# A change to a kernel

A Trainium2 kernel in raw Bass. Each change is traced through the code before it is run; then its result is given, and at the end why.

## The inputs

From the reference program:

~~~python
D_MODEL = 1024
BATCH = 1
SEQ = 256
DEPTH = 2
RMS_EPS = 1e-6
L2_EPS = 1e-6
NEG_INF = -1e30
DN_HEADS = 4
DN_HEAD_DIM = 128
DN_WIDTH = DN_HEADS * DN_HEAD_DIM
DN_CONV = 4
DN_CHUNK = 64
SC_GROUPS = 4
SC_WIDTH = SC_GROUPS * 128
SC_CONV = 3
SWA_Q_HEADS = 16
SWA_KV_HEADS = 2
SWA_HEAD_DIM = 64
SWA_WINDOW = 128
SWA_BLOCK = 128
FFN_DIM = 3584
N_EXPERTS = 8
TOP_K = 2
EXPERT_DIM = 3584
EVEN_IN_SIZES = (DN_WIDTH, DN_WIDTH, DN_WIDTH,
                 DN_WIDTH,
                 DN_HEADS, DN_HEADS,
                 SC_WIDTH, SC_WIDTH, SC_WIDTH)
EVEN_IN = sum(EVEN_IN_SIZES)
EVEN_MIX = DN_WIDTH + SC_WIDTH
ODD_IN_SIZES = (SWA_Q_HEADS * SWA_HEAD_DIM, SWA_KV_HEADS * SWA_HEAD_DIM, SWA_KV_HEADS * SWA_HEAD_DIM)
ODD_IN = sum(ODD_IN_SIZES)
ODD_MIX = SWA_Q_HEADS * SWA_HEAD_DIM
kernel_name = "hybrid_deltanet_shortconv_swa_moe"
_drawn_inputs = setup_inputs
def setup_inputs(seed: int = 0) -> dict:
    key = jax.random.key(seed)
    ks = iter(jax.random.split(key, 32))
    f32 = jnp.float32
    ne = (DEPTH + 1) // 2
    no = DEPTH // 2
    def dense(shape, fan_in):
        return jax.random.normal(next(ks), shape, f32) * (fan_in ** -0.5)
    def gain(shape):
        return 1.0 + 0.05 * jax.random.normal(next(ks), shape, f32)
    x = jax.random.normal(next(ks), (BATCH, SEQ, D_MODEL), f32)
    a_init = jax.random.uniform(next(ks), (ne, DN_HEADS), f32, 1.0, 16.0)
    dt = jnp.exp(jax.random.uniform(next(ks), (ne, DN_HEADS), f32,
                                    float(np.log(1e-3)), float(np.log(1e-1))))
    return {
        "x": x,
        "ev_norm1": gain((ne, D_MODEL)),
        "ev_w_in": dense((ne, D_MODEL, EVEN_IN), D_MODEL),
        "ev_conv_qkv": dense((ne, DN_CONV, 3 * DN_WIDTH), DN_CONV),
        "ev_a_log": jnp.log(a_init),
        "ev_dt_bias": dt + jnp.log(-jnp.expm1(-dt)),
        "ev_o_norm": gain((ne, DN_HEAD_DIM)),
        "ev_conv_sc": dense((ne, SC_CONV, SC_WIDTH), SC_CONV),
        "ev_w_out": dense((ne, EVEN_MIX, D_MODEL), EVEN_MIX),
        "ev_norm2": gain((ne, D_MODEL)),
        "ev_ffn_w1": dense((ne, D_MODEL, FFN_DIM), D_MODEL),
        "ev_ffn_w3": dense((ne, D_MODEL, FFN_DIM), D_MODEL),
        "ev_ffn_w2": dense((ne, FFN_DIM, D_MODEL), FFN_DIM),
        "od_norm1": gain((no, D_MODEL)),
        "od_w_in": dense((no, D_MODEL, ODD_IN), D_MODEL),
        "od_q_norm": gain((no, SWA_HEAD_DIM)),
        "od_k_norm": gain((no, SWA_HEAD_DIM)),
        "od_sinks": 0.5 * jax.random.normal(next(ks), (no, SWA_Q_HEADS), f32),
        "od_w_out": dense((no, ODD_MIX, D_MODEL), ODD_MIX),
        "od_norm2": gain((no, D_MODEL)),
        "od_router": dense((no, D_MODEL, N_EXPERTS), D_MODEL),
        "od_moe_w1": dense((no, N_EXPERTS, D_MODEL, EXPERT_DIM), D_MODEL),
        "od_moe_w3": dense((no, N_EXPERTS, D_MODEL, EXPERT_DIM), D_MODEL),
        "od_moe_w2": dense((no, N_EXPERTS, EXPERT_DIM, D_MODEL), EXPERT_DIM),
    }
def setup_inputs(seed=0):
    import zlib
    import numpy as np
    out = dict(_drawn_inputs(seed))
    spreads = {}
    factors = {'od_q_norm': 2.837, 'od_k_norm': 2.747, 'od_sinks': 16.594}
    for name, (base, spread) in spreads.items():
        noise = np.random.default_rng([zlib.crc32(name.encode()), seed]).standard_normal(out[name].shape)
        drawn = base * np.exp(spread * noise) if base else spread * noise
        out[name] = __import__('jax').numpy.asarray(drawn.astype(out[name].dtype))
    for name, factor in factors.items():
        out[name] = (out[name] * factor).astype(out[name].dtype)
    return out
~~~

## The kernel

This version passes the check below. Parts that the changes do not touch are left out, as marked.

~~~python
from contextlib import ExitStack
import numpy as np
import concourse.bass as bass
from concourse import mybir
F32 = mybir.dt.float32
F32R = mybir.dt.float32r
I32 = mybir.dt.int32
U32 = mybir.dt.uint32
ALU = mybir.AluOpType
ACT = mybir.ActivationFunctionType
AX = mybir.AxisListType
P = 128
D = 1024
T = 256
TT = T // P
KD = D // P
H = 4
GW = 512
F = 3584
# ... lines 20 to 22 left out
CAP = 3 * P // 4
# ... lines 24 to 26 left out
UNIT = KD * GW
HALF = UNIT // 2
NS = 3
# ... lines 30 to 36 left out
U_ROUTER = U_OUT1 + 2
U_MOE = U_ROUTER + 1
NB = 8
SB = 2
SBW = F // SB
STRIPS = 4
SW = P // STRIPS
SG = CAP // SW
SN = SBW // STRIPS
YN = D // STRIPS
SC = SBW // P
# ... lines 48 to 50 left out
RAW_USES = U_MOE // NS
EVEN_COL = {U_Q: 0, U_K: 512, U_V: 1024, U_Z: 1536, U_BG: 2056, U_CG: 2568, U_XIN: 3080}
C_ID, C_UI, C_US, C_ONE, C_IOTA, C_TOK, C_MAIN = 0, 128, 256, 384, 512, 640, 642
# ... lines 54 to 76 left out
def build_program(nc, a, out):
    with ExitStack() as ctx:
        def sb(name, shape, dt=F32):
            return ctx.enter_context(nc.sbuf_tensor(name, shape, dt))
        def sem(names):
            return [ctx.enter_context(nc.semaphore(n)) for n in names.split()]
        raw = [sb(f"raw{s}", [P, UNIT]) for s in range(NS)]
        whi, wlo, wide = [], [], []
# ... lines 85 to 89 left out
        hThi = sb("hThi", [P, KD, T], F32R)
        hTlo = sb("hTlo", [P, KD, T], F32R)
# ... lines 92 to 101 left out
        ident, upper, strict, ones, iota = (cst[:, c:c + P] for c in (C_ID, C_UI, C_US, C_ONE, C_IOTA))
# ... lines 103 to 110 left out
        def ar(at, *shape):
            return view(arena, at, *shape)
# ... lines 113 to 118 left out
        xn = ar(0, TT, D)
# ... lines 120 to 159 left out
        xg, ys = ar(0, D), ar(D, D)
        xghi, xglo = hThi[:, :, 0:CAP], hTlo[:, :, 0:CAP]
        ss, rs = sm(0, TT), sm(2, TT)
# ... lines 163 to 175 left out
        ps = [ctx.enter_context(nc.psum_tensor(f"ps{n}", [P, GW], F32)) for n in range(8)]
# ... lines 177 to 179 left out
        def by_slot(t):
            return t[:, 0:4 * CAP].rearrange("p (c i) -> p c i", i=CAP)
        def pairs(t):
            return t[:, :].rearrange("p (k t) -> p k t", k=2)
        raw_full = sem("raw_full0 raw_full1 raw_full2")
        hi_ready, lo_ready, unit_used = sem("hi_ready lo_ready unit_used")
# ... lines 186 to 190 left out
        rs_ready, gains_in = sem("rs_ready gains_in")
# ... lines 192 to 213 left out
        def split_hi(act, u, s, n, size=UNIT, halves=(0, 1)):
# ... lines 215 to 217 left out
            for h in halves:
                part = slice(h * size // 2, (h + 1) * size // 2)
                act.copy(whi[s][:, part], raw[s][:, part]).then_inc(hi_ready, 1)
        def split_lo(dve, u, s, size=UNIT, halves=(0, 1)):
            for h in halves:
                part = slice(h * size // 2, (h + 1) * size // 2)
# ... lines 224 to 230 left out
        def product(pe, to, lhi, llo, rhi, rlo, first, last):
            pe.matmul(to, lhi, rhi, start=first, stop=False)
            pe.matmul(to, lhi, rlo, start=False, stop=False)
            return pe.matmul(to, llo, rhi, start=False, stop=last)
        def tokens_by_columns(pe, u, to, tile, n=GW, s=None, left=None, fresh=None):
# ... lines 236 to 311 left out
        def column_block(w, c0, n=GW):
# ... lines 313 to 326 left out
        def first_loads(sp, u0, w1, w3, order=(0, 1, 2)):
# ... lines 328 to 339 left out
        def act_silu(act, tiles, u, g):
# ... lines 341 to 344 left out
            for t in range(tiles):
                act.activation(sil[rows, t, :], H1[t][rows, :], ACT.Silu,
                               scale=1.0 if tiles == 1 else rs[:, t:t + 1]).then_inc(sil_ready, 1)
        def act_aT(act, g, at=0):
# ... lines 349 to 359 left out
        def dve_aT(dve, g, at=0):
# ... lines 361 to 365 left out
        def pe_turn(pe, g, at=0):
# ... lines 367 to 370 left out
        def down(pe, to, s, half, first, last, at=0):
# ... lines 372 to 387 left out
        PROJ = [ps[4:6], ps[6:8], ps[0:2]]
# ... lines 389 to 393 left out
        BANKS = [0, 1, 0, 1, 0, 1, 2]
        PAIR = [slice(0, 2), slice(2, 4)]
        NAT = [4, 5, 2, 3]
# ... lines 397 to 414 left out
        def even_scalar(act):
# ... lines 416 to 431 left out
            def take(n, dst):
                act.wait_ge(unit_used, n + 1)
                for b in range(2):
                    act.copy(dst[:, PAIR[b], :], pairs(PROJ[BANKS[n]][b])).then_inc(proj_taken, 1)
# ... lines 436 to 441 left out
            for n in range(3):
                take(n, conv_in[n][:, :, 3:3 + T])
                act.wait_ge(proj_taken, 2 * n + 2)
                for c in range(H):
                    act.activation((Q, K, V)[n][:, c, :], conv_in[n][:, c, 0:T], ACT.Copy,
                                   scale=convw[:, H * n + c, 0:1]).then_inc(tap_ready, 1)
# ... lines 448 to 468 left out
            for b in range(2):
                act.wait_ge((z_half, unit_used)[b], (1, 7)[b])
                act.activation(zs[:, PAIR[b], :], pairs(PROJ[2][b]), ACT.Silu).then_inc(proj_taken, 1)
            for t, b in BLOCKS:
                act.wait_ge(tri_init, 2 * t + b + 1)
                act.copy(TB[t][:, 0, PAIR[b]], pair_of(ps[4 + 2 * t + b])).then_inc(T_ready, 1)
            for n in range(1, LEVELS):
                for t, b in BLOCKS:
                    act.wait_ge(m1_ps, 4 * (n - 1) + 2 * t + b + 1)
                    act.copy(M1[t][:, PAIR[b]], pair_of(ps[2 * t + b])).then_inc(m1_ready, 1)
                if n in (1, 2):
                    half = PAIR[n - 1]
                    act.copy(hThi[:, 4:8][:, half], ysc[:, half]).then_inc(mix_hi, 1)
            low, high = HALVES
            for t in range(TT):
                act.wait_ge(x_ps, t + 1)
                act.copy(Xoff[t][high], four(ps[t])[high]).then_inc(x_ready, 1)
            for t in range(TT):
# ... lines 487 to 490 left out
                act.activation(Bm[t][low, :, high], four(ps[4 + t])[low], ACT.Copy, scale=-1.0).then_inc(B_last, 1)
            act.wait_ge(u_ps, 1)
            act.copy(Vn[:, 0], heads(ps[0])).then_inc(u_ready, 1)
            act.wait_ge(u_ps, 3)
            act.copy(wT, heads(ps[2])).then_inc(u_ready, 1)
            act.wait_ge(s1_ps, 1)
            act.copy(S1, heads(ps[7])).then_inc(s1_ready, 1)
# ... lines 498 to 502 left out
            for t in range(TT):
                tok = slice(t * P, t * P + P)
                act.wait_ge(mix_ready, t + 1)
                act.copy(hThi[:, 0:4, tok], Q[:, :, tok]).then_inc(mix_hi, 1)
# ... lines 507 to 516 left out
        def even_vector(dve):
# ... lines 518 to 525 left out
            dve.tensor_tensor(wablo[:, :], wab, wabhi[:, :].bitcast(F32), ALU.subtract).then_inc(wab_lo, 1)
# ... lines 527 to 529 left out
            for n, part in enumerate(QUARTERS):
                dve.wait_ge(*((q_hi, n + 1) if n < 3 else (hi_ready, 2)))
                dve.tensor_tensor(wlo[U_Q][:, part], raw[U_Q][:, part], whi[U_Q][:, part].bitcast(F32),
                                  ALU.subtract).then_inc(*((q_lo, 1) if n < 3 else (lo_ready, 2)))
# ... lines 534 to 590 left out
            dve.wait_ge(unit_used, 5)
# ... lines 592 to 620 left out
            dve.wait_ge(unit_used, 6)
# ... lines 622 to 628 left out
            for n, (dst, scale) in enumerate(((KN[:, 0], kd), (KN[:, 1], kg), (Vn[:, 0], beta[:, 0, :]),
                                              (Vn[:, 1], beta[:, 1, :]))):
                dve.wait_ge(nat_ps, n + 1)
                dve.tensor_tensor(dst, heads(ps[NAT[n]]), along(scale, P), ALU.mult).then_inc(nat_ready, 1)
# ... lines 633 to 640 left out
            for t in range(TT):
                dve.wait_ge(kk_ps, 2 * t + 1)
                kk = heads(ps[NAT[2 * t]])
                for s in HALVES:
                    dve.tensor_tensor(Adiag[t][s], kk[s, :, s], Achunk[s, t, :, s], ALU.mult).then_inc(dve_step, 1)
# ... lines 646 to 650 left out
                dve.tensor_tensor(TB[t][:, 1], over_heads(eye64), Aoff[t], ALU.subtract).then_inc(B_ready, 2)
# ... lines 652 to 659 left out
            for n in range(1, LEVELS):
# ... lines 661 to 665 left out
                if n in (2, 3):
                    half = PAIR[n - 2]
                    dve.wait_ge(mix_hi, n - 1)
                    dve.tensor_tensor(hTlo[:, 4:8][:, half], ysc[:, half], hThi[:, 4:8][:, half].bitcast(F32),
                                      ALU.subtract).then_inc(mix_lo, 1)
                for t in range(TT):
# ... lines 672 to 676 left out
                    dve.tensor_tensor(x, x, four(ps[4 + 2 * t])[rows], ALU.subtract).then_inc(T_ready, 2)
                    dve.wait_ge(B_ready, j)
                    x = TB[t][:, 1]
                    dve.tensor_tensor(x, x, four(ps[5 + 2 * t]), ALU.subtract).then_inc(B_ready, 2)
# ... lines 681 to 685 left out
            dve.tensor_tensor(Vn[:, 1], Vn[:, 1], heads(ps[5]), ALU.subtract).then_inc(vnew_ready, 1)
# ... lines 687 to 701 left out
            for t in range(TT):
                tok = slice(t * P, t * P + P)
                dve.wait_ge(mix_hi, 3 + t)
                dve.tensor_tensor(hTlo[:, 0:4, tok], Q[:, :, tok], hThi[:, 0:4, tok].bitcast(F32),
                                  ALU.subtract).then_inc(mix_lo, 1)
# ... lines 707 to 709 left out
            for n in range(4):
# ... lines 711 to 715 left out
                dve.wait_ge((out_ps, unit_used)[t], (h + 1, U_OUT0 + h + 1)[t])
                x = xres[:, t, h * GW:h * GW + GW]
                dve.tensor_tensor(x, x, OUT0[h][t][:, :], ALU.add).then_inc(out_added, 1)
        def even_tensor(pe):
# ... lines 720 to 733 left out
            def project(n, cs=range(H)):
# ... lines 735 to 738 left out
                for c in cs:
                    ch = slice(c * P, c * P + P)
                    to = pairs(PROJ[BANKS[n]][c // 2])[:, c % 2, :]
# ... lines 742 to 748 left out
                if H - 1 in cs:
                    ins.then_inc(unit_used, 1)
# ... lines 751 to 757 left out
            def project_first():
# ... lines 759 to 767 left out
                ins.then_inc(unit_used, 1)
# ... lines 769 to 806 left out
            for n in range(4):
                pe.wait_ge(nat_ready, n + 1)
                t = n // 2
                tok = slice(t * P, t * P + P)
# ... lines 811 to 816 left out
            def project_out(h, t, ks):
                s, tok = (U_OUT0 + h) % NS, slice(t * P, t * P + P)
# ... lines 819 to 912 left out
            for h in range(2):
                for t in range(TT):
                    ins = project_out(h, t, range(H))
                    ins.then_inc(*((delta_done, 1) if (h, t) == (1, 1) else ((out_ps, unit_used)[t], 1)))
            pe_turn_x(pe, 1, 0)
            project_out(1, 1, range(H, KD)).then_inc(unit_used, 1)
# ... lines 919 to 931 left out
        def dense_scalar(act):
# ... lines 933 to 935 left out
            act.wait_ge(rs_ready, 1)
            split_hi(act, u0 + 2, 2, n0)
            act_silu(act, TT, u0, 0)
            def turned(i, banks=H1):
                for t in range(TT):
                    act.wait_ge(aT_ps, 2 * i + t + 1)
                    if t and not (isinstance(i, int) and i == 0):
                        act.wait_ge(unit_used, down_unit(i - 1) + 1)
                    act.copy(aThi[:, t], heads(banks[t])).then_inc(aThi_ready, 1)
# ... lines 945 to 961 left out
        def dense_vector(dve):
# ... lines 963 to 966 left out
            def add_y(n):
# ... lines 968 to 970 left out
                else:
                    dve.wait_ge(unit_used, down_unit(NF - 1) + 1)
                x = xres[:, t, h * GW:h * GW + GW]
                dve.tensor_tensor(x, x, y_of(t, h), ALU.add).then_inc(y_added, 1)
            def turned(i, banks=H1):
                for t in range(TT):
                    dve.wait_ge(aThi_ready, 2 * i + t + 1)
                    dve.tensor_tensor(aTlo[:, t], heads(banks[t]), aThi[:, t].bitcast(F32),
                                      ALU.subtract).then_inc(aTlo_ready, 1)
# ... lines 980 to 1000 left out
        def dense_tensor(pe):
            def up(u, s, to, free=None):
# ... lines 1003 to 1006 left out
                ins.then_inc(unit_used, 1)
            def up_first(t, ks):
                wh, wl = band(whi[0], KD, GW), band(wlo[0], KD, GW)
                tok = slice(t * P, t * P + P)
# ... lines 1011 to 1036 left out
            up_first(1, high).then_inc(unit_used, 1)
            up(u0 + 1, 1, H3)
            def step(i, first=False):
# ... lines 1040 to 1052 left out
                ins.then_inc(unit_used, 1)
# ... lines 1054 to 1057 left out
            for n, (t, h) in enumerate(YQ):
                ins = down_part(NF - 1, 2, t, h, False, True)
                ins.then_inc(y_done if n < 3 else unit_used, 1)
                if n == 2:
                    pe_turn_x(pe, 2, 0)
        (qkv_ps, qkv_taken, h_sq, h_ms, h_rt, k_ready, qT_ps, qT_ready, kT_ready, sc_ps, neg_max,
         p_ready, pT_ps, pT_ready, pT_late, av_ps, es_in, es_exp, recip_ready, recip_ps, recip_taken, ao_ready, aoT_hi, aoT_lo, mask_ready) = sem(
# ... lines 1065 to 1070 stand in the diff
        QBANK = [7, 6, 0, 1]
        BLOCK = [(0, 0), (1, 0), (0, 1), (1, 1)]
        def group(j):
            t, b = BLOCK[j // 2]
# ... lines 1075 to 1080 left out
        def ao(m):
            t, b = BLOCK[m]
            return qkv[:, t, b * GW:b * GW + GW].rearrange("p (c i) -> p c i", c=4)
        def ao_place(m):
            t, b = BLOCK[m]
            return slice(4 * b, 4 * b + 4), slice(t * P, t * P + P)
# ... lines 1087 to 1094 left out
        def odd_scalar(act):
# ... lines 1096 to 1100 left out
            act.wait_ge(rs_ready, 2)
            def take_turned(b):
                act.wait_ge(qT_ps, b + 2)
                act.activation(qT[:, 2 * b:2 * b + 2, :], pairs(ps[QBANK[b]]), ACT.Copy, scale=qgain).then_inc(qT_ready, 1)
            act.wait_ge(mask_in, 16)
            act.copy(mask_r, masks).then_inc(mask_ready, 1)
            act.copy(ident_r, ident).then_inc(mask_ready, 1)
            act.activation(zero_r, ident, ACT.Copy, scale=0.0).then_inc(mask_ready, 1)
            def head_root(c):
                hs = GROUPS[c][2]
                act.wait_ge(h_ms, c + 1)
                act.activation(hrs[:, :, hs], hss[:, :, hs], ACT.Sqrt, scale=float(HD) if c else 1.0).then_inc(h_rt, 1)
            late = U_OUT1 + 1
            def exps(j, four=range(4)):
# ... lines 1115 to 1119 left out
                for h in four:
                    hh = 4 * g + h
                    at, to = (h // 2) * keys, place(h) * keys
                    act.activation(prob[j % 2][:, to:to + keys], ps[2 * (j % 2) + h % 2][:, at:at + keys], ACT.Exp,
                                   scale=hrs[:, t, hh:hh + 1], bias=nmax[t][:, hh:hh + 1], accum_out=rsum[t][:, hh:hh + 1]).then_inc(p_ready, 1)
# ... lines 1125 to 1128 left out
            for c, (col, n, hs) in enumerate(GROUPS):
                for t in range(TT):
                    if t == 0:
                        act.wait_ge(qkv_ps, c + 1)
                    else:
                        act.wait_ge(unit_used, U_IN1 + c + 1)
                    act.activation(qkv[:, t, col:col + n], (KV_PS[t] if c == 0 else ps[2 * c + t])[:, 0:n], ACT.Copy,
                                   scale=rs[:, t:t + 1]).then_inc(qkv_taken, 1)
# ... lines 1137 to 1152 left out
            def turned_late(j):
                act.wait_ge(pT_ps, j + 1)
                act.wait_ge(av_ps, j - 1)
                act.copy(probT[j % 2][:, 4:8, :], ps[5][:, :].rearrange("p (c i) -> p c i", c=4)).then_inc(pT_late, 1)
            def take_recips(m):
                act.wait_ge(recip_ps, m + 1)
                act.wait_ge(ao_ready, m)
                act.copy(recip_cols, heads(RECIP)).then_inc(recip_taken, 1)
            def out_hi(m):
                ks, tok = ao_place(m)
                act.wait_ge(ao_ready, m + 1)
                act.copy(hThi[:, ks, tok], ao(m)).then_inc(aoT_hi, 1)
# ... lines 1165 to 1182 left out
            turned_late(6)
            exps(7, (2, 3))
            out_hi(2)
            turned_late(7)
# ... lines 1187 to 1198 stand in the diff
            link(dve.tensor_scalar(neg_sinks, sinks, -1.0, None, ALU.mult))
            def take_turned(b):
                dve.wait_ge(qT_ps, b + 2)
                dve.tensor_scalar(qT[:, 2 * b:2 * b + 2, :], pairs(ps[QBANK[b]]), qgain, None, ALU.mult).then_inc(qT_ready, 1)
            def maxima(j):
# ... lines 1204 to 1206 left out
                hs = slice(4 * g, 4 * g + 4)
# ... lines 1208 to 1221 left out
            def recips(m):
                t, b = BLOCK[m]
                hs = slice(8 * b, 8 * b + 8)
# ... lines 1225 to 1236 left out
            def out_lo(m):
                ks, tok = ao_place(m)
                dve.wait_ge(aoT_hi, m + 1)
                dve.tensor_tensor(hTlo[:, ks, tok], ao(m), hThi[:, ks, tok].bitcast(F32),
                                  ALU.subtract).then_inc(aoT_lo, 1)
# ... lines 1242 to 1292 left out
                if j % 2:
                    if j < 7:
                        sink_terms(j // 2 + 1)
                    outputs(j // 2)
# ... lines 1297 to 1307 stand in the diff
                    for t in range(TT):
                        ins = pe.transpose(pairs(ps[QBANK[b]])[:, k % 2, t * P:t * P + P],
                                           qkv[:, t, k * P:k * P + P], ident)
                ins.then_inc(qT_ps, 1)
            def keys_values():
                s, n = U_IN1 % NS, GROUPS[0][1]
                wh, wl = band(whi[s], KD, n), band(wlo[s], KD, n)
                for b in range(4):
                    pe.wait_ge(lo_ready, 2 * U_IN1 + b // 2 + 1)
                    pe.wait_ge(hT_ready, 8 + b + 1)
                    for t in range(TT):
                        tok = slice(t * P, t * P + P)
                        for k in (2 * b, 2 * b + 1):
                            ins = product(pe, KV_PS[t][:, 0:n], hThi[:, k, tok], hTlo[:, k, tok], wh[:, k], wl[:, k],
                                          k == 0, k == KD - 1)
                        if b == 3:
                            ins.then_inc((qkv_ps, unit_used)[t], 1)
                    if b == 0:
                        pe_turn_x(pe, 2, 1)
            def scores(j):
# ... lines 1328 to 1333 left out
                for h in range(4):
                    hh = 4 * g + h
                    rows = slice(HD * (hh % 2), HD * (hh % 2) + HD)
# ... lines 1337 to 1340 left out
            def queries(t, ks):
                s, tok = (U_IN1 + 2) % NS, slice(t * P, t * P + P)
# ... lines 1343 to 1347 left out
            for c, (col, n, hs) in enumerate(GROUPS):
                if c == 0:
                    keys_values()
                if c == 2:
# ... lines 1352 to 1362 left out
                    queries(1, range(KD)).then_inc(unit_used, 1)
                for t in range(TT if c == 1 else 0):
                    ins = tokens_by_columns(pe, U_IN1 + c, ps[2 * c + t][:, 0:n], t, n=n)
                    ins.then_inc((qkv_ps, unit_used)[t], 1)
# ... lines 1367 to 1382 left out
            def values(j):
                t, g = group(j)
                b, part = g // 2, 2 * (g % 2)
# ... lines 1386 to 1404 left out
            def project_out(h, t, ks):
                s, tok = (U_OUT1 + h) % NS, slice(t * P, t * P + P)
                wh, wl = band(whi[s], KD, GW), band(wlo[s], KD, GW)
                pe.wait_ge(lo_ready, 2 * (U_OUT1 + h) + 2)
                for k in ks:
                    pe.wait_ge(aoT_lo, t + 1 + 2 * (k // 4))
                    ins = product(pe, OUT[t][h][:, :], hThi[:, k, tok], hTlo[:, k, tok], wh[:, k], wl[:, k],
                                  k == 0, k == KD - 1)
                return ins
            for j in range(8):
# ... lines 1415 to 1419 left out
                elif j < 6:
# ... lines 1421 to 1433 left out
            project_out(0, 1, range(KD)).then_inc(unit_used, 1)
            project_out(1, 1, range(KD // 2))
            pe_turn_x(pe, 3, 0)
            project_out(1, 1, range(KD // 2, KD)).then_inc(unit_used, 1)
        (rt_in, rt_exp, rank_in, rank_ps, flag_ready, sel_ready, ix_ps, ix_ready, xn_out, xg_in, xg_ps, gate_ready,
# ... lines 1439 to 1445 stand in the diff
        old_in, y_group, tok_ready = sem("old_in y_group tok_ready")
# ... lines 1447 to 1453 stand in the diff
        YS = [ps[6][:, 0:YN], ps[6][:, YN:2 * YN], ps[7][:, 0:YN]]
        Y_LAST = [ps[n][:, 0:YN] for n in (6, 7, 0)]
        INDEX = ps[7][:, YN:YN + 2]
        silu3, gated = ar(2048, SG, SN), ar(5888, SG, SN)
        def slots_of(t):
            return Psel[:, t, 0:CAP]
        def strip(j):
            return slice(SW * j, SW * j + SW)
        out_t = out[0].rearrange("(t p) d -> p t d", p=P)
        def is_at(e, n):
            return isinstance(e, int) and e == n
        def start_of(e):
            return 0 if is_at(e, 0) else (UP_UNITS + DOWN_UNITS) * SB * e - DOWN_UNITS
        def up_at(e, b):
            if is_at(e, 0):
                return UP_UNITS * b
            return (UP_UNITS + DOWN_UNITS) * b
        def down_at(e, b):
            if b == 0:
                return e, SB * UP_UNITS if is_at(e, 0) else SB * UP_UNITS + DOWN_UNITS
            return e + 1, 0 if is_at(e, NE - 1) else UP_UNITS
        def unit(q, e, at):
            return U_MOE + U_PASS * q + start_of(e) + at
        def shifted(e, at):
            return at if is_at(e, 0) else at + NB - DOWN_UNITS
        def buffer(e, at):
            return shifted(e, at) % NB
        def fills(q, e, at):
            s = buffer(e, at)
            before = (0 if is_at(e, 0) else SB * (UP_UNITS + DOWN_UNITS) // NB * e - 1) + U_PASS // NB * q
            return (RAW_USES if s < NS else 0) + before + shifted(e, at) // NB + 1
# ... lines 1485 to 1490 left out
        def experts_sync(sp):
            def put(q, e, at, k, n, source):
                s, u = buffer(e, at), unit(q, e, at)
# ... lines 1494 to 1501 stand in the diff
            def up(q, e, b):
                for i in range(UP_UNITS):
                    w, k0 = (w1m, w3m)[i // 4], 2 * (i % 4)
                    put(q, e, up_at(e, b) + i, 2, SBW, w[bass.ds(e, 1), :, k0:k0 + 2, SBW * b:SBW * b + SBW].rearrange(
                        "e p k n -> p (e k) n"))
            def down(q, e, b):
                x, at = down_at(e, b)
                for i in range(DOWN_UNITS):
                    c0, n = SC * b + 4 * i, down_rows(i)
                    put(q, x, at + i, n, D, w2m[bass.ds(e, 1), :, c0:c0 + n, :].rearrange("e p c n -> p (e c) n"))
            def expert(q, e):
                up(q, e, 0)
                if not is_at(e, 0):
# ... lines 1515 to 1530 left out
        def experts_gpsimd(pool):
# ... lines 1532 to 1534 left out
            pool.dma_start(xn_rows.rearrange("(t p) d -> p t d", p=P), xn).then_inc(xn_out, 16)
            def gather(n):
# ... lines 1537 to 1540 left out
                pool.indirect_dma_start(xg[0:CAP], None, xn_rows, bass.IndirectOffsetOnAxis(
                    ap=slot_tok[0:CAP, n:n + 1], axis=0)).then_inc(xg_in, 16)
            def scatter_add(n):
                pool.wait_ge(ys_ready, SG * STRIPS * (n + 1))
                pool.wait_ge(sc_sent, 16 * n + 16)
                taken = min(CAP, T - CAP * (n // NE))
                pool.indirect_dma_start(out[0], bass.IndirectOffsetOnAxis(ap=slot_tok[0:taken, n:n + 1], axis=0),
                                        ys[0:taken], None, compute_op=ALU.add).then_inc(sc_sent, 16)
            def gather_sums(n):
                pool.wait_ge(xg_ps, n + 1)
                pool.wait_ge(sc_sent, 16 * n + 16)
                pool.indirect_dma_start(xg[0:CAP], None, out[0], bass.IndirectOffsetOnAxis(
                    ap=slot_tok[0:CAP, n:n + 1], axis=0)).then_inc(old_in, 16)
            def scatter(n):
                pool.wait_ge(ys_ready, SG * STRIPS * (n + 1))
                taken = min(CAP, T - CAP * (n // NE))
# ... lines 1557 to 1574 left out
                pool.wait_ge(sc_sent, 16 * PASSES * NE + 16)
            pool.wait_ge(sc_sent, 16 * NE + 16)
        def experts_scalar(act):
# ... lines 1578 to 1588 stand in the diff
                for g in range(SG):
                    if not is_at(m, 0):
                        act.wait_ge(h_gated, SG * m - SG + g + 1)
                    act.activation(silu3[:, g], H1S[g][:, 0:SN], ACT.Silu).then_inc(h_sil, 1)
            def expert_out(q, e):
                n = NE * q + e
                x, at = down_at(e, 1)
                act.wait_ge(unit_used, unit(q, x, at + DOWN_UNITS))
                act.wait_ge(sc_sent, 16 * n + 16)
                for g in range(SG):
                    for j in (0, 1):
                        act.activation(ys[strip(g), YN * j:YN * j + YN], YS[g][strip(j)], ACT.Copy,
                                       scale=slot_gate[strip(g), bass.ds(n, 1)]).then_inc(ys_ready, 1)
            def expert(q, e):
                silu(q, e, 0)
                if not is_at(e, 0):
                    expert_out(q, e - 1)
                silu(q, e, 1)
                if not is_at(e, NE - 1):
# ... lines 1608 to 1621 left out
        def experts_vector(dve):
# ... lines 1623 to 1629 left out
            dve.wait_ge(unit_used, U_ROUTER + 1)
# ... lines 1631 to 1647 left out
            dve.tensor_tensor(second, v[2], v[0], ALU.subtract).then_inc(rt_in, 1)
# ... lines 1649 to 1671 left out
                link(dve.tensor_tensor(gate, oh1, along(v[0], NE), ALU.mult))
                link(dve.tensor_tensor(tmp, oh2, along(v[1], NE), ALU.mult))
                dve.tensor_tensor(tok_gate[:, :, 0:NE, 1], gate, tmp, ALU.add).then_inc(tok_ready, 1)
            def select(q, e, n):
# ... lines 1676 to 1681 stand in the diff
                                      ALU.is_equal).then_inc(sel_ready, 1)
            def link2(ins, n):
                ins.then_inc(rcol_ready, 1)
                dve.wait_ge(rcol_ready, n + 1)
            def indexed(n):
                dve.wait_ge(ix_ps, n + 1)
                dve.tensor_copy(slot_tok[0:CAP, bass.ds(n, 1)], INDEX[0:CAP, 0:1]).then_inc(ix_ready, 1)
# ... lines 1689 to 1695 stand in the diff
                for g in range(SG):
                    dve.wait_ge(h_sil, SG * m + g + 1)
                    if not is_at(m, 0):
                        dve.wait_ge(aT_turned, SG * m - SG + g + 1)
                    dve.tensor_tensor(gated[:, g], silu3[:, g], H3S[g][:, 0:SN], ALU.mult).then_inc(h_gated, 1)
                for g in range(SG):
                    dve.wait_ge(h_gated, SG * m + g + 1)
                    dve.transpose(aT[b][:, g], gated[:, g]).then_inc(aT_turned, 1)
            def expert_out(q, e):
# ... lines 1705 to 1707 left out
                dve.wait_ge(unit_used, unit(q, x, at + DOWN_UNITS))
                dve.wait_ge(sc_sent, 16 * n + 16)
                for g in range(SG):
                    for j in (2, 3):
                        dve.tensor_scalar(ys[strip(g), YN * j:YN * j + YN], YS[g][strip(j)],
                                          slot_gate[strip(g), bass.ds(n, 1)], None, ALU.mult).then_inc(ys_ready, 1)
            def expert(q, e):
                n = NE * q + e
                if not is_at(e, NE - 1):
                    select(q, e + 1, n + 1)
                activations(q, e, 0)
                if not is_at(e, 0):
                    expert_out(q, e - 1)
                if not is_at(e, NE - 1):
                    indexed(n + 1)
                activations(q, e, 1)
                if not is_at(e, NE - 1):
                    gathered(n + 1)
            def last_out(q):
# ... lines 1727 to 1729 left out
                for g in range(SG):
                    if g < SG - 1:
                        dve.wait_ge(y_group, (SG - 1) * q + g + 1)
                    else:
                        dve.wait_ge(unit_used, U_MOE + U_PASS * (q + 1))
                    for j in range(STRIPS):
                        col = slice(YN * j, YN * j + YN)
                        dve.scalar_tensor_tensor(ys[strip(g), col], Y_LAST[g][strip(j)], slot_gate[strip(g), n:n + 1],
                                                 xg[strip(g), col], ALU.mult, ALU.add).then_inc(ys_ready, 1)
            def moe(q):
                n0 = NE * q
                select(q, 0, n0)
                if q == 0:
# ... lines 1743 to 1746 left out
                    dve.tensor_scalar(flag[0:1, 0:1], cnt[0:1, 0:1], float(CAP), None,
# ... lines 1748 to 1758 left out
            more = dve.value_load(flag[0:1, 0:1], min_val=0, max_val=1)
            with dve.If(more == 1):
                for q in range(1, PASSES):
# ... lines 1762 to 1767 stand in the diff
            for b in range(4):
                pe.wait_ge(hT_ready, 12 + b + 1)
# ... lines 1770 to 1775 stand in the diff
            pe.wait_ge(rt_rows, 1)
# ... lines 1777 to 1782 stand in the diff
            pe.matmul(ps[6][:, NE:2 * NE], strict, chosen[:, 1, :], start=True, stop=False)
            pe.matmul(ps[6][:, NE:2 * NE], ones, chosen[:, 0, :], start=False, stop=True)
# ... lines 1785 to 1790 stand in the diff
                pe.wait_ge(tok_ready, 1)
                if not is_at(n, 0):
                    pe.wait_ge(gate_ready, n)
                for t in range(TT):
                    ins = pe.matmul(INDEX[0:CAP], slots_of(t),
                                    tok_gate[:, t, bass.ds(e, 1), :].rearrange("p n c -> p (n c)"),
                                    start=t == 0, stop=t == 1)
                ins.then_inc(ix_ps, 1)
            def turn_in(n):
# ... lines 1800 to 1815 stand in the diff
                    at = up_at(e, b) + i
                    s = buffer(e, at)
                    w = weights(s, 2, SBW).rearrange("p k (b j i) -> p k j b i", j=STRIPS, i=SW)
                    to = (H1S, H3S)[i // 4]
# ... lines 1820 to 1831 stand in the diff
                to, shared = (Y_LAST, ()) if is_at(e, NE - 1) else (YS, (0, 1))
                if shared and b == 0 and 0 in units:
                    pe.matmul(ps[6][:, :].rearrange("p (h k) -> p h k", h=2), zero_r,
                              over_heads(mask_r.rearrange("p a i -> p (a i)"), 2), start=True, stop=False)
                for i in units:
# ... lines 1837 to 1840 left out
                    order = [(c, g) for c in range(down_rows(i)) for g in range(SG)]
                    for c, g in sorted(order, key=lambda cg: cg[1]) if final else order:
                        cc = 4 * i + c
                        if cc == 0:
                            pe.wait_ge(aT_turned, SG * blocks(q, e, b) + g + 1)
                        for j in range(STRIPS):
                            ins = pe.matmul(to[g][strip(j)], aT[b][:, g, SW * cc:SW * cc + SW],
                                            w[:, c, YN * j:YN * j + YN],
                                            start=b == 0 and cc == 0 and g not in shared, stop=b == SB - 1 and cc == SC - 1 and not (shared and g == 0))
                        if final and c == down_rows(i) - 1 and g < SG - 1:
                            ins.then_inc(y_group, 1)
                    ins.then_inc(unit_used, 1)
            def expert(q, e):
                n = NE * q + e
                pe.wait_ge(xT_ready, 2 * n + 2)
                up(q, e, 0)
                if not is_at(e, 0):
                    down(q, e - 1, 1)
                up(q, e, 1, range(UP_UNITS // 2))
                if not is_at(n, 0):
                    pe.wait_ge(ys_ready, SG * STRIPS * n)
                if not is_at(e, NE - 1):
                    index(q, e + 1)
                up(q, e, 1, range(UP_UNITS // 2, UP_UNITS))
                if is_at(e, NE - 1):
                    pe.wait_ge(h_sil, SG * SB * (n + 1))
# ... lines 1867 to 1948 left out
~~~

## The check

Each version is built for the chip and then run in the instruction-level simulator with its race detector on. The run must end, and the outputs must be finite and agree with the reference within bounds. A version can fail by a data race, a semaphore race, a deadlock, NaN or inf, wrong values, a read of memory that it has not written, or a refusal by the build. The simulator fills memory that was never written with NaN and refuses most reads of bytes that still belong to an earlier tile.

## Change 1, to the kernel above

~~~diff
--- before.py
+++ after.py
@@ -1065,6 +1065,10 @@
             "qkv_ps qkv_taken h_sq h_ms h_rt k_ready qT_ps qT_ready kT_ready sc_ps neg_max "
             "p_ready pT_ps pT_ready pT_late av_ps es_in es_exp recip_ready recip_ps recip_taken ao_ready aoT_hi aoT_lo mask_ready")
         QK = QH + KVH
+        DENSE = [1, 2, 3, 4, 5]
+        dense_hi, dense_lo_ready, dense_ps, dense_taken = sem("dense_hi dense_lo_ready dense_ps dense_taken")
+        def dense_raw(k):
+            return raw[k // 2][:, (k % 2) * SBW:(k % 2) * SBW + GW]
         def place(h):
             return 2 * (h % 2) + h // 2
         GROUPS = [(QH * HD, 2 * KVH * HD, slice(QH, QK)), (0, GW, slice(0, QH // 2)), (GW, GW, slice(QH // 2, QH))]
@@ -1187,12 +1191,21 @@
             take_recips(3)
             out_hi(3)
             act.dma_start(route_gain, a["od_norm2"].to_broadcast([P, D])).then_inc(gain_in, 16)
+            for k in DENSE:
+                act.wait_ge(raw_full[k // 2], 16 * (RAW_USES + 1))
+                act.copy(whi[2][:, k * GW:k * GW + GW], dense_raw(k)).then_inc(dense_hi, 1)
             act_turned(act, 3, 0)
             for t in range(TT):
                 act_square(act, 3, 0, t)
             act_square(act, 3, 1, 0)
         def odd_vector(dve):
             link = linker(dve)
+            def dense_lo(ks):
+                for k in ks:
+                    dve.wait_ge(dense_hi, DENSE.index(k) + 1)
+                    part = slice(k * GW, k * GW + GW)
+                    dve.tensor_tensor(wlo[2][:, part], dense_raw(k), whi[2][:, part].bitcast(F32),
+                                      ALU.subtract).then_inc(dense_lo_ready, 1)
             dve_turned(dve, 2, 1)
             dve_root(dve, 2, link)
             lo_u(dve, U_IN1 + 2)
@@ -1297,11 +1310,13 @@
             out_lo(3)
             for n in range(4):
                 if n == 3:
+                    dense_lo(DENSE[:3])
                     dve_turned(dve, 3, 0)
                 t, h = divmod(n, 2)
                 dve.wait_ge((out_ps, unit_used)[t], (3 + h, U_OUT1 + h + 1)[t])
                 x = xres[:, t, h * GW:h * GW + GW]
                 dve.tensor_tensor(x, x, OUT[t][h][:, :], ALU.add).then_inc(out_added, 1)
+            dense_lo(DENSE[3:])
         def odd_tensor(pe):
             def turn_q(b):
                 for k in (2 * b, 2 * b + 1):
@@ -1439,7 +1454,10 @@
          ys_ready, sc_sent, rcol_ready) = sem(
             "rt_in rt_exp rank_in rank_ps flag_ready sel_ready ix_ps ix_ready xn_out xg_in xg_ps gate_ready "
             "ys_ready sc_sent rcol_ready")
-        FIRST = ps[0:2]
+        def in_banks(n):
+            return ps[2:4] if is_at(n, 0) else ps[0:2]
+        dense_rows = ar(2048, TT, GW)
+        GATHERED = GW // STRIPS
         second = sm(468, TT)
         by_expert = Psel[0:NE].rearrange("p t i -> p (t i)")
         rt_rows, rt_ps = sem("rt_rows rt_ps")
@@ -1447,7 +1465,7 @@
         xT_ready, h_sil, h_gated, aT_turned = sem("xT_ready h_sil h_gated aT_turned")
         W = raw + wide[0:NB - NS]
         w_full = raw_full + sem("w_full3 w_full4 w_full5 w_full6 w_full7")
-        W_FREE = {3: U_MOE - 2, 4: U_MOE - 2, 5: U_MOE - 1, 6: U_MOE - 1, 7: U_MOE}
+        W_FREE = {3: U_MOE - 2, 4: U_MOE - 2, 5: U_MOE - 1, 6: U_MOE - 1}
         xT = ar(4640, KD, CAP)
         aT = [ar(7232 + SG * SN * n, SG, SN) for n in range(SB)]
         H1S, H3S = ps[0:SG], ps[SG:2 * SG]
@@ -1494,8 +1512,10 @@
                 if q == 0 and is_at(e, 0) and at < NB:
                     if at < NS:
                         sp.wait_ge(lo_ready, 2 * (u - NS + 1))
+                    elif at < NB - 1:
+                        sp.wait_ge(unit_used, W_FREE[at])
                     else:
-                        sp.wait_ge(unit_used, W_FREE[at])
+                        sp.wait_ge(dense_ps, TT)
                 else:
                     sp.wait_ge(unit_used, u - NB + 1)
                 sp.dma_start(weights(s, k, n), source).then_inc(w_full[s], 16)
@@ -1578,11 +1598,17 @@
             act_turned(act, 3, 1)
             act_square(act, 3, 1, 1)
             act_root(act, 3)
+            def dense_out(t):
+                act.wait_ge(dense_ps, t + 1)
+                act.activation(dense_rows[:, t, :], ps[t][:, :], ACT.Copy, scale=rs[:, t:t + 1]).then_inc(dense_taken, 1)
+            act.wait_ge(rs_ready, 3)
+            dense_out(0)
             act.wait_ge(rt_in, 1)
             act.activation(second, second, ACT.Exp).then_inc(rt_exp, 1)
+            dense_out(1)
             def gathered(n):
                 act.wait_ge(xg_ps, n + 1)
-                act.copy(xT[:, 0:4, :], by_slot(FIRST[0])).then_inc(xT_ready, 1)
+                act.copy(xT[:, 0:4, :], by_slot(in_banks(n)[0])).then_inc(xT_ready, 1)
             def silu(q, e, b):
                 act.wait_ge(unit_used, unit(q, e, up_at(e, b) + UP_UNITS // 2))
                 m = blocks(q, e, b)
@@ -1676,6 +1702,8 @@
                 if not is_at(n, 0):
                     dve.wait_ge(ix_ps, n)
                     dve.wait_ge(sel_ready, 2 * n)
+                    if is_at(n, 1):
+                        dve.wait_ge(unit_used, U_MOE + 1)
                 link2(dve.tensor_copy(rcol, slot_of[:, :, bass.ds(e, 1)].rearrange("p t n -> p (t n)")), n)
                 for t in range(TT):
                     dve.tensor_scalar(slots_of(t), iota[:, 0:CAP], float(CAP * q), rcol[:, t:t + 1], ALU.add,
@@ -1689,7 +1717,7 @@
                 dve.tensor_copy(slot_gate[0:CAP, bass.ds(n, 1)], INDEX[0:CAP, 1:2]).then_inc(gate_ready, 1)
             def gathered(n):
                 dve.wait_ge(xg_ps, n + 1)
-                dve.tensor_copy(xT[:, 4:8, :], by_slot(FIRST[1])).then_inc(xT_ready, 1)
+                dve.tensor_copy(xT[:, 4:8, :], by_slot(in_banks(n)[1])).then_inc(xT_ready, 1)
             def activations(q, e, b):
                 m = blocks(q, e, b)
                 dve.wait_ge(unit_used, unit(q, e, up_at(e, b) + UP_UNITS))
@@ -1762,6 +1790,15 @@
                     moe(q)
             dve.nop()
         def experts_tensor(pe):
+            def dense(t, ks):
+                tok = slice(t * P, t * P + P)
+                for k in ks:
+                    if t == 0:
+                        pe.wait_ge(dense_lo_ready, DENSE.index(k) + 1)
+                    part = slice(k * GW, k * GW + GW)
+                    ins = product(pe, ps[t][:, :], hThi[:, k, tok], hTlo[:, k, tok], whi[2][:, part], wlo[2][:, part],
+                                  k == DENSE[0], k == DENSE[-1])
+                return ins
             s = U_ROUTER % NS
             wh, wl = band(whi[s], KD, NE), band(wlo[s], KD, NE)
             pe.wait_ge(lo_ready, 2 * U_ROUTER + 2)
@@ -1770,6 +1807,10 @@
                 for k in (2 * b, 2 * b + 1):
                     ins = product(pe, ps[4][0:NE, 0:T], wh[:, k], wl[:, k], hThi[:, k, :], hTlo[:, k, :],
                                   k == 0, k == KD - 1)
+                if b < 3:
+                    ins = dense(0, [k for k in DENSE if k // 2 == b])
+                    if b == 2:
+                        ins.then_inc(dense_ps, 1)
                 if b == 0:
                     pe_turn_x(pe, 3, 1)
             ins.then_inc(unit_used, 1)
@@ -1777,6 +1818,7 @@
             for t in range(TT):
                 ins = pe.transpose(ps[5][:, t * NE:t * NE + NE], by_expert[:, t * P:t * P + P], ident[0:NE, 0:NE])
             ins.then_inc(rt_ps, 1)
+            dense(1, DENSE[:3])
             pe.wait_ge(rank_in, 1)
             chosen = lgt[8]
             pe.matmul(ps[6][:, 0:NE], strict, chosen[:, 0, :], start=True, stop=True)
@@ -1785,6 +1827,7 @@
             for t in range(TT):
                 ins = pe.matmul(ps[6][:, 32:32 + NE], ones, chosen[:, t, :], start=t == 0, stop=t == 1)
             ins.then_inc(rank_ps, 1)
+            dense(1, DENSE[3:]).then_inc(dense_ps, 1)
             def index(q, e):
                 n = NE * q + e
                 pe.wait_ge(sel_ready, 2 * n + 2)
@@ -1800,16 +1843,25 @@
                 pe.wait_ge(xg_in, 16 * n)
                 pe.wait_ge(h_sil, SG * SB * n)
                 for k in range(KD):
-                    ins = pe.transpose(by_slot(FIRST[k // 4])[:, k % 4, :], xg[0:CAP, k * P:k * P + P], ident[0:CAP, 0:CAP])
+                    ins = pe.transpose(by_slot(in_banks(n)[k // 4])[:, k % 4, :], xg[0:CAP, k * P:k * P + P], ident[0:CAP, 0:CAP])
                 ins.then_inc(xg_ps, 1)
             def gather_first():
                 pe.wait_ge(sel_ready, TT)
                 pe.wait_ge(xn_ready, 2 * TT)
                 for k in range(KD):
                     for t in range(TT):
-                        ins = pe.matmul(by_slot(FIRST[k // 4])[:, k % 4, :], xn[:, t, k * P:k * P + P], slots_of(t),
+                        ins = pe.matmul(by_slot(in_banks(0)[k // 4])[:, k % 4, :], xn[:, t, k * P:k * P + P], slots_of(t),
                                         start=t == 0, stop=t == TT - 1)
                 ins.then_inc(xg_ps, 1)
+            def gather_dense():
+                pe.wait_ge(dense_taken, TT)
+                for g in range(SG):
+                    for t in range(TT):
+                        for j in range(STRIPS):
+                            pe.matmul(H1S[g][strip(j), 0:GATHERED].rearrange("p (b i) -> p b i", i=SW),
+                                      slots_of(t)[:, strip(g)],
+                                      dense_rows[:, t].rearrange("p (b j i) -> p j b i", j=STRIPS, i=SW)[:, j],
+                                      start=False, stop=False)
             def up(q, e, b, units=range(UP_UNITS)):
                 m = blocks(q, e, b)
                 for i in units:
@@ -1820,12 +1872,16 @@
                     if i % 4 == 0 and not is_at(m, 0):
                         pe.wait_ge((h_sil, h_gated)[i // 4], SG * m)
                     pe.wait_ge(w_full[s], 16 * fills(q, e, at))
+                    dense_part = q == 0 and is_at(m, 0) and i < 4
                     for kk in range(2):
                         k = 2 * (i % 4) + kk
+                        c0 = GATHERED if dense_part and k in DENSE else 0
                         for g in range(SG):
                             for j in range(STRIPS):
-                                ins = pe.matmul(to[g][strip(j), 0:SN].rearrange("p (b i) -> p b i", i=SW),
-                                                xT[:, k, strip(g)], w[:, kk, j], start=k == 0, stop=k == KD - 1)
+                                ins = pe.matmul(to[g][strip(j), c0:SN].rearrange("p (b i) -> p b i", i=SW),
+                                                xT[:, k, strip(g)], w[:, kk, j, c0 // SW:], start=k == 0, stop=k == KD - 1)
+                        if dense_part and k == 0:
+                            gather_dense()
                     ins.then_inc(unit_used, 1)
             def down(q, e, b, units=range(DOWN_UNITS), last=False):
                 x, at = down_at(e, b)
~~~

### Trace

1. The hunks, in order.
 - Odd setup: `DENSE = [1..5]`, four semaphores, `dense_raw(k)` viewing 512 columns of `raw[k // 2]`.
 - `odd_scalar`: five copies into `whi[2]`, `dense_hi`.
 - `odd_vector`: `dense_lo` into `wlo[2]`, three at n == 3, two after the loop.
 - `in_banks` replaces `FIRST`: `ps[2:4]` for n = 0. `dense_rows = ar(2048, TT, GW)`.
 - `W_FREE` loses entry 7; `put` at 7 waits `dense_ps` 2.
 - `experts_scalar`: `dense_out` from `ps[0]`, `ps[1]`.
 - `select`: extra wait at n = 1.
 - `experts_tensor`: `dense` pieces, `gather_dense`, narrowed `up`.

2. Raw views. `put` loads k0, k0+1 at SBW = 3584/2 = 1792 columns each, so at = 0, 1, 2 hold k = 0..1, 2..3, 4..5 of w1 for expert 0. `dense_raw(1)` is `raw[0][:, 1792:2304]`, `dense_raw(2)` is `raw[1][:, 0:512]`, `dense_raw(5)` is `raw[2][:, 1792:2304]`. Each is columns 0..511 of the right k. The wait `16 * (RAW_USES + 1)` equals 16 × `fills(0, 0, at)` for at < 3, the value that PE uses. The count agrees.

3. Is `whi[2]` free? U_MOE is a multiple of 3, as the slot arithmetic needs, so U_ROUTER has slot 2. `band(whi[s], KD, NE)` uses 8 × 8 = 64 columns. The dense parts use columns 512 to 3071, disjoint from it. The old tenant is U_IN1 + 2, read by `queries`. ACT writes after `out_hi(3)`, whose `ao_ready` 4 descends from scores, hence from the queries. DVE's `wlo[2]` write waits `dense_hi`. No overlap remains.

4. Can the raw wait deadlock? ACT waits `raw_full[2]`, whose DMA waits `lo_ready` 2 × (U_ROUTER + 1). The router's split lines are left out; the verdict cannot rest on guessing them. With those splits before, ACT finishes five copies, DVE at n == 3 does k = 1, 2, 3, then `dve_turned(3, 0)`. PE's second half of `project_out(1, 1)` and `pe_turn_x(3, 0)` need only earlier adds (n = 0 and n = 2). At b = 0 PE needs `dense_lo_ready` 1; then `pe_turn_x(3, 1)` follows the n = 3 add. At b = 2 it needs `dense_lo_ready` 5, from the end of `odd_vector`, which waits only on ACT's earlier copies. No cycle shows.

5. Dense products. For t = 0 the pieces are [1], [2, 3], [4, 5]; start is at k == 1 and stop at k == 5. The last has `dense_ps` 1. For t = 1: [1, 2, 3] then [4, 5], `dense_ps` 2. PE has already waited for all five low parts. `hT_ready` up to 15 covers k = 0..5. Router sums stay in `ps[4]`, another bank, so its accumulation bits are untouched. At b = 3 `ins` is again the router's last matmul, so `unit_used` keeps its place.

6. Are `ps[0]` and `ps[1]` free then? Scores use `ps[0..3]`, and their readers finish before the outputs exist. The banks of `OUT` and `pe_turn_x` stand on left-out lines, so reuse there is not decidable from print. `dense(0, ...)` starts after `hT_ready` 13, and the t = 1 writes only after the router.

7. Values. `split_hi` copies raw weights plainly, and the router uses the same hT, so the gain cannot come from those copies; the gain's place is otherwise unprinted. `dense_out` multiplies by `rs[:, t:t+1]` after `rs_ready` 3, token rows on partitions. That supplies the factor missing from hT, consistent with `act_silu` and the qkv takes. PSUM is read by ACT, which is legal.

8. Arena. `dense_rows` covers 2048..3071; `silu3` covers 2048..3391. `xn` ends at 2047. `silu` waits `unit_used` for four units, and `gather_dense` sits inside unit 0, so its reads precede. Whether `route_gain` or other unprinted views lie there is not shown.

9. Gather columns. Weight column = 128b + 32j + i. `to[g][strip(j), 0:128]` holds b = 0..3, i.e. columns 0..511 over all j. `w[:, kk, j, 4:]` with `c0:SN` gives 10 × 32 = 320 = 448 − 128. `slots_of(t)[:, strip(g)]` is [128, 32] against [128, 4, 32], output 32 partitions × 128. Shapes agree, all fp32.

10. Accumulation. k = 0 has c0 = 0 and start=True for every g, j, so columns 0..447 have their bits set in each bank × quadrant; the Trainium skill's PSUM page says a write without the first flag then adds. `gather_dense` adds k = 1..5 for 128 columns, k = 6, 7 add in full, stop at 7. For k = 1..5 only columns from 128 are added directly. The sum is complete once each.

11. Does k = 0 overwrite `ps[0]`, `ps[1]` before `dense_out`, since `gather_dense` waits `dense_taken` only afterwards? Before `up`, `pe.wait_ge(xT_ready, 2)` needs both copies of `gathered(0)`. ACT's copy follows `dense_out(1)` on its queue, and the Trainium skill's PSUM page calls the ScalarE queue strict FIFO. So both reads precede the k = 0 writes.

12. `ps[2:4]` for n = 0: PE writes it, ACT reads `ps[2]`, DVE `ps[3]`, and `xT_ready` 2 precedes `H1S[2]` and `H3S[0]`. Later n keep `ps[0:2]` under the old waits.

13. `slots_of` is now read late, in unit 0. `select` for n = 1 waits `unit_used` U_MOE + 1, which unit 0's last matmul raises. Unit 0 needs ACT's `dense_taken` and loads, not that select. Guarded, no cycle.

14. Refills. at = 8 into `raw[0]` waits U_MOE + 1, after `gather_dense`, hence after ACT and DVE read the raws through `dense_hi`, `dense_lo_ready`, `dense_ps`, `dense_taken`. at = 7 waits `dense_ps` 2, which follows the router on PE, so it subsumes the removed U_MOE wait. Loads 0..2 come earlier in SP order, so blocking there harms nothing.

15. Forecast: no printed fault. The riskiest new access is unit 0's write of `ps[0]` and `ps[1]` over the dense sums, closed by `pe.wait_ge(xT_ready, 2 * n + 2)`. Residual doubt is in the unprinted bank and arena assignments and the router split's place. A pass is expected.

Verdict before the run: it passes the check (chance of passing: 77 in 100).

### Result

The version passed the check. It also gave the right result on a Trainium2 chip.

## Why change 1 passed

A near version failed with a data race:

~~~text
PsumBankConflict: PSUM bank conflict (core 0): PE WRITE(ps3) and the earlier DVE READ(ps3) both use PSUM bank 3, partitions 0-31, and nothing orders them: the earlier instruction is DVE instruction #485 and engine PE is only synchronized with DVE instructions through #484.
Prior Instruction I-3041 : DVE TensorTensor wait:S[aT_turned]>=1 out=[dt.float32@arena_set+5888:[[10304, 128], [1, 448]]] in=[dt.float32@arena_set+2048:[[10304, 128], [1, 448]], dt.float32@ps3_set:[[512, 128], [1, 448]]] op=AluOpType.mult  update:S[h_gated]++1
[cut]
~~~

From that version to this one:

~~~diff
--- before.py
+++ after.py
@@ -1455,5 +1455,6 @@
             "rt_in rt_exp rank_in rank_ps flag_ready sel_ready ix_ps ix_ready xn_out xg_in xg_ps gate_ready "
             "ys_ready sc_sent rcol_ready")
-        FIRST = ps[2:4]
+        def in_banks(n):
+            return ps[2:4] if is_at(n, 0) else ps[0:2]
         dense_rows = ar(2048, TT, GW)
         GATHERED = GW // STRIPS
@@ -1608,5 +1609,5 @@
             def gathered(n):
                 act.wait_ge(xg_ps, n + 1)
-                act.copy(xT[:, 0:4, :], by_slot(FIRST[0])).then_inc(xT_ready, 1)
+                act.copy(xT[:, 0:4, :], by_slot(in_banks(n)[0])).then_inc(xT_ready, 1)
             def silu(q, e, b):
                 act.wait_ge(unit_used, unit(q, e, up_at(e, b) + UP_UNITS // 2))
@@ -1717,5 +1718,5 @@
             def gathered(n):
                 dve.wait_ge(xg_ps, n + 1)
-                dve.tensor_copy(xT[:, 4:8, :], by_slot(FIRST[1])).then_inc(xT_ready, 1)
+                dve.tensor_copy(xT[:, 4:8, :], by_slot(in_banks(n)[1])).then_inc(xT_ready, 1)
             def activations(q, e, b):
                 m = blocks(q, e, b)
@@ -1843,5 +1844,5 @@
                 pe.wait_ge(h_sil, SG * SB * n)
                 for k in range(KD):
-                    ins = pe.transpose(by_slot(FIRST[k // 4])[:, k % 4, :], xg[0:CAP, k * P:k * P + P], ident[0:CAP, 0:CAP])
+                    ins = pe.transpose(by_slot(in_banks(n)[k // 4])[:, k % 4, :], xg[0:CAP, k * P:k * P + P], ident[0:CAP, 0:CAP])
                 ins.then_inc(xg_ps, 1)
             def gather_first():
@@ -1850,5 +1851,5 @@
                 for k in range(KD):
                     for t in range(TT):
-                        ins = pe.matmul(by_slot(FIRST[k // 4])[:, k % 4, :], xn[:, t, k * P:k * P + P], slots_of(t),
+                        ins = pe.matmul(by_slot(in_banks(0)[k // 4])[:, k % 4, :], xn[:, t, k * P:k * P + P], slots_of(t),
                                         start=t == 0, stop=t == TT - 1)
                 ins.then_inc(xg_ps, 1)
~~~

The easiest place to break is which banks receive the gathered rows. With `ps[0]` and `ps[1]` now holding the dense sums, the first gather moves to `ps[2:4]`. Later gathers must not follow it.

CAP = 96 and SW = 32, so SG = 3: `H1S` is `ps[0:3]` and `H3S` is `ps[3:6]`. For n = 1, `turn_in` waits `pe.wait_ge(h_sil, SG * SB * n)`, which is `h_sil` 6. That covers ACT's six reads of the H1 banks. It says nothing of DVE's block m = 1 reads of `H3S`, which raise `h_gated` to 4, 5 and 6. Banks 0 and 1 are therefore ordered; bank 3 is not.

`return ps[2:4] if is_at(n, 0) else ps[0:2]` keeps later gathers on the covered banks. At n = 0 no expert block has used `ps[3]` yet.

The near version had `FIRST = ps[2:4]` for every n. Its message names the DVE read of `ps3` in `activations`: `silu3` at 2048, output `gated` at 5888, waiting `aT_turned` 1, hence block m = 1, g = 0. The printed part of the message does not name the PE instruction. The only PE writes whose bank the repair moves are those of `turn_in`, and `up` waits `h_gated` before it writes `H3S` again, so the write is the transposes of `turn_in(1)` for k = 4 to 7.

The rule, from the message and the Trainium skill's PSUM page, is that two engines on one bank and quadrant must be ordered.

The trace in hindsight. The forecast was right. Step 12 decided the near version's point, but only in the words "Later n keep `ps[0:2]` under the old waits": it chose the right banks without testing that `h_sil` covers ACT's reads and not DVE's block m = 1 read of `ps[3]`. Step 15 named another access as the riskiest, and step 11 had closed it soundly.

Step 4 is false in "PE's second half of `project_out(1, 1)` and `pe_turn_x(3, 0)` need only earlier adds": `project_out` waits `lo_ready` and `aoT_lo`, and no add.

Steps 3, 4, 6, 7 and 8 lean on left-out lines: unit slots, router splits and `pe_turn_x`, bank assignments, the gain's place, arena views. The pass settles those doubts for the checked run, and the chip's right result adds to it.

To carry over. When a change moves a gather to other PSUM banks for its first use, check for each later use that the waits before it cover the reads of every engine that still reads those banks.
